# A change to a kernel

A Trainium2 kernel in raw Bass. Each change is traced through the code before it is run; then its result is given, and at the end why.

## The inputs

From the reference program:

~~~python
D_MODEL = 2048
BATCH = 1
SEQ = 256
DEPTH = 1
N_DIFF_HEADS = 8
DIFF_QK_DIM = 64
DIFF_V_DIM = 2 * DIFF_QK_DIM
N_DSA_HEADS = 8
DSA_HEAD_DIM = 128
N_IDX_HEADS = 16
IDX_DIM = 64
INDEX_TOPK = 256
D_FF = ((8 * D_MODEL // 3 + 255) // 256) * 256
ROPE_THETA = 500000.0
ROPE_FRACTION = 4
Q_BLOCK = 128
ADA_CHUNKS = 6
RMS_EPS = 1e-6
DIFF_Q = N_DIFF_HEADS * 2 * DIFF_QK_DIM
DIFF_K = N_DIFF_HEADS * 2 * DIFF_QK_DIM
DIFF_V = N_DIFF_HEADS * DIFF_V_DIM
DSA_Q = N_DSA_HEADS * DSA_HEAD_DIM
DSA_K = DSA_HEAD_DIM
DSA_V = DSA_HEAD_DIM
IDX_Q = N_IDX_HEADS * IDX_DIM
IDX_K = IDX_DIM
IDX_W = N_IDX_HEADS
PROJ_SIZES = (DIFF_Q, DIFF_K, DIFF_V, DSA_Q, DSA_K, DSA_V, IDX_Q, IDX_K, IDX_W)
PROJ_TOTAL = sum(PROJ_SIZES)
MIX_WIDTH = DIFF_V + N_DSA_HEADS * DSA_HEAD_DIM
GRID_W = 64
N_META = 16
EPS = 1e-6
NEG_INF = -1e30
NA_HEADS = 8
NA_HEAD_DIM = 128
NA_WIN_ROWS = 8
NA_WIN_COLS = 16
NA_COL_BLOCK = 16
NA_KEY_COLS = NA_COL_BLOCK + NA_WIN_COLS
MLA_HEADS = 8
MLA_Q_RANK = 512
def setup_inputs(seed=0):
    out = dict(first_inputs(seed))
    for name, value in second_inputs(seed + 1).items():
        if name != "x":
            out[name + "_2"] = value
    return out
def setup_inputs(seed=0):
    import zlib
    import numpy as np
    out = dict(_drawn_inputs(seed))
    spreads = {}
    factors = {'g_ffn_post': 3.429,
     'lambda_q1': 8.0,
     'na_q_g_2': 3.783,
     'na_k_g_2': 3.006,
     'na_meta_bias_2': 11.905,
     'mla_cq_g_2': 4.405,
     'mla_q_g_2': 4.319,
     'mla_k_g_2': 4.763,
     'conv_b_2': 30.433,
     'na_rpb_2': 5.655,
     'na_out_g_2': 2.758,
     'mla_out_g_2': 2.79,
     'ffn_norm_g_2': 4.083}
    for name, (base, spread) in spreads.items():
        noise = np.random.default_rng([zlib.crc32(name.encode()), seed]).standard_normal(out[name].shape)
        drawn = base * np.exp(spread * noise) if base else spread * noise
        out[name] = __import__('jax').numpy.asarray(drawn.astype(out[name].dtype))
    for name, factor in factors.items():
        out[name] = (out[name] * factor).astype(out[name].dtype)
    return out
~~~

## The kernel

This version passes the check below. Parts that the changes do not touch are left out, as marked.

~~~python
from contextlib import ExitStack
import math
import numpy as np
import concourse.bass as bass
from concourse import mybir
from concourse.alu_op_type import AluOpType as ALU
F32 = mybir.dt.float32
F32R = mybir.dt.float32r
I32 = mybir.dt.int32
ACT = mybir.ActivationFunctionType
AX = mybir.AxisListType.X
P = 128
D = 2048
KT = D // P
S = 256
# ... lines 16 to 20 left out
COLS = 512
UK = 4
RAW = 4
SPLIT = 2
# ... lines 25 to 60 left out
def constants():
# ... lines 62 to 85 left out
    p = np.arange(P)
# ... lines 87 to 92 left out
    positions = np.concatenate([META + np.arange(S), [META - 1], np.arange(META - 1)]).astype(np.float32)
# ... lines 94 to 103 left out
FREED_NA = BLOCKS_NA - 11
FREED_OUT2 = BLOCKS_OUT2 - 11
FREED_ALL = BLOCKS_ALL - 22
# ... lines 107 to 112 stand in the diff
UNIT_OUT1 = UNIT_INDEX + 4 * (ADA_OUT1 - ADA_INDEX)
def in1_unit(part, n):
    return 19 * part + (n // 2 * 4 + (3 if n % 2 else 1) if n < 8 else 8 + n)
def in1_width(n):
    return PROJ1 - 10 * COLS if ORDER_IN1[n] == 10 else COLS
# ... lines 118 to 121 left out
def ada_unit_at(s, q):
    if s >= ADA_INDEX:
        return UNIT_INDEX + 4 * (s - ADA_INDEX) + q
    part, half = divmod(s - ADA_IN1, 2)
# ... lines 126 to 131 left out
class Count:
    def __init__(self, at=0):
        self.at, self.i, self.per = at, None, 0
# ... lines 135 to 138 left out
        self.at, self.i = self.start + self.per * times, None
    def value(self, more=0, every=1):
        n = (self.at + more) // every
        return n if self.i is None or not self.per else n + self.i * (self.per // every)
    def rounds(self):
        return self.value(RAW, RAW)
class Chain:
    def __init__(self, eng, sem):
        self.eng, self.sem, self.n = eng, sem, Count()
    def __call__(self, *links):
        for ins in links:
            ins.then_inc(self.sem, 1)
        self.n.at += len(links)
        self.eng.wait_ge(self.sem, self.n.value())
def program(nc, a):
    with ExitStack() as ctx:
# ... lines 155 to 157 left out
        def place(name, shape, dt=F32, at=None):
            size = 4 * int(np.prod(shape[1:]))
            if at is None:
                at, cursor[0] = cursor[0], (cursor[0] + size + 31) // 32 * 32
            return nc.alloc_sbuf_tensor_at(name, shape, dt, offset=at)
# ... lines 163 to 194 left out
        rstd = place("rstd", [P, 4])
# ... lines 196 to 218 left out
        (proj, rope1, posf, causal, vtok, score, relu, selbias, ikk, dout, sheets, turned), end = over(
# ... lines 220 to 222 left out
        assert end <= arena_end, end - arena_end
        vtok_at, sheets_at = arena + 4 * (43 * S + 6 * S + S + 3 * P), end - 12288
        assert vtok_at + 8 * D <= end - 12288 - 4 * 8 * S
# ... lines 226 to 228 left out
        rows_x = place("rows_x", [64, S], at=vtok_at + 4 * 2 * 9 * P)
        (rope_s, rope_c), _ = over(sheets_at, ("rope_s", [P, 2, 2, S]), ("rope_c", [P, 2, 2, S]))
# ... lines 231 to 236 stand in the diff
                                           ("branch_a_ssq", [P, 2, S]))
        branch_f_ssq = place("branch_f_ssq", [P, 2, S], at=x_lo_at + 4 * D)
        res2_ssq = place("res2_ssq", [P, 2, NC], at=arena)
        (proj2, vtok2, sheets2, turned2, na_out, mla_out), end = over(
            arena, ("proj2", [P, 43, N2]), ("vtok2", [P, 3, 8, P]), ("sheets2", [P, 3, 2, N2]),
            ("turned2", [P, 2, 3 * S]), ("na_out", [P, 8, NC]), ("mla_out", [P, 8, NC]))
        assert end <= arena_end, end - arena_end
        sq_wide = place("sq_wide", [P, 7, N2], at=end - 4 * 8 * NC)
        stat2 = place("stat2", [16, 2, N2], at=end - 4 * 2 * 8 * NC - 4 * 2 * 3 * S)
# ... lines 246 to 253 left out
        bank = [ctx.enter_context(nc.psum_tensor(f"bank{i}", [P, COLS], F32)) for i in range(8)]
# ... lines 255 to 262 left out
        tile_done = sem("tile_done")
        bank_freed = sem("bank_freed")
        up_freed = sem("up_freed")
        ada_cols = sem("ada_cols")
        ada_copied = sem("ada_copied")
# ... lines 268 to 281 left out
        n_sq, n_col, n_rstd, n_bc, n_app, n_hi, n_lo = (sem("norm_" + s) for s in (
            "squared", "summed", "rstd", "spread", "applied", "high", "low"))
        r_sin, r_cos, r_sum, r_out = sem("rope_sin"), sem("rope_cos"), sem("rope_summed"), sem("rope_copied")
# ... lines 285 to 310 left out
        norms, at = {}, dict(sq=0, col=0, presum=0, norm=0, group=0, use=0, split=0)
        def norm(name, n, dim, groups, uses, split=False, presum=None, given=None, shared=None, direct=0,
# ... lines 313 to 316 left out
            tiles = 0 if given is not None else sum(len(g) for g in groups) + (shared is not None)
# ... lines 318 to 324 left out
        def g_col(v, rows=P):
            return vec[0:rows, v:v + 1]
        def one(rows=P):
# ... lines 328 to 352 left out
        for part, first_tile in (("na_q0", 0), ("na_q1", 4), ("na_k0", 8), ("na_k1", 12)):
# ... lines 354 to 376 left out
            return bank[1 if g % 2 else 3] if g < 16 else bank[4 * (g % 2) + 3]
        def square_ring(name):
# ... lines 379 to 384 stand in the diff
            if name == "diff":
# ... lines 386 to 391 stand in the diff
            return n["first"][what] + {"norm": 1, "group": len(n["groups"]), "use": len(n["uses"]),
                                       "split": len(n["uses"]), "col": 1 if n["presum"] is not None else
                                       sum(len(g) for g in n["groups"]) + (n["shared"] is not None)}[what]
        def pair(k):
            return rope1[:, k, :].unsqueeze(1).broadcast_to([P, 2, S])
        RA, RB, RM = cst[:, C_RA:C_RA + P], cst[:, C_RB:C_RB + P], cst[0:64, C_RM:C_RM + 64]
        turns1 = [(rows_x[:, :], rope1[0:64, 5, :], rope1[0:64, 4, :], cst[0:64, C_RX:C_RX + 64], None, rows_x[:, :])]
        turns1 += [(x, pair(k + 1), pair(k), rot, None, x) for x, k, rot in (
# ... lines 400 to 403 left out
        def rope_buf(which, ring, src):
            if which == "one":
                b = (rope_s if ring == 0 else rope_c)
# ... lines 407 to 413 stand in the diff
            if buf is rope_s or buf is rope_c:
                v = buf[0:rows, r % 2, :, :]
                return v if len(src.shape) == 3 else buf[0:rows, r % 2, 0, :]
            return buf[0:rows, r % 2, 0:width]
        K16 = [(4 * q, 4) for q in range(4)]
        K_O = K16[2:] + K16[:2]
        K44 = [(4 * q, 4) for q in range(8)] + [(32 + 3 * q, 3) for q in range(4)]
        FOUR = [P] * 4
        TAIL1 = [P, P, PROJ1 - 42 * P]
# ... lines 423 to 431 left out
        def _(sp):
            u = Count()
            def load(src, nk, ncol):
# ... lines 435 to 437 left out
                if u.at >= RAW:
                    sp.wait_ge(raw_free[slot], u.value(0, RAW))
                dst = raw[slot][:, 0:nk * ncol].rearrange("p (k c) -> p k c", k=nk)
                sp.dma_start(dst, src).then_inc(raw_loaded[slot], 16)
# ... lines 442 to 504 left out
            sp.wait_ge(tile_done, 4 + 4 * (BLOCKS_OUT1 + 22 + 4))
# ... lines 506 to 528 left out
        def _(pool):
# ... lines 530 to 539 left out
            def presum(name, src):
                both, n = norms[name]["presum"], norms[name]["n"]
                pool.wait_ge(n_presum, added_up.value())
                chain(pool.tensor_tensor(both[:, 1, 0:n], src, src, ALU.mult))
                pool.tensor_tensor(both[:, 0, 0:n], both[:, 0, 0:n], both[:, 1, 0:n], ALU.add).then_inc(n_presum, 1)
                added_up.at += 1
            def presum_blocks(name, buf, freed):
                n = norms[name]["n"]
                with pool.Fori(0, 3) as i:
                    added_up.enter(i, 4)
                    chain.n.enter(i, 4)
                    for m in range(4):
                        pool.wait_ge(bank_freed, 4 + 4 * freed + i * 4 + m + 1)
# ... lines 553 to 587 left out
            def rotate_cos(which, after):
                steps, first = TURNS[which]
                after()
                for j, (src, _, cos, _, _, _) in enumerate(steps):
                    r = first + j
                    if r >= 2:
                        pool.wait_ge(r_out, r - 1)
                    pool.tensor_tensor(rope_at(rope_buf(which, 1, src), r, src), src, cos,
                                       ALU.mult).then_inc(r_cos, 1)
            def add_branch(name, branch, first):
                for t in range(KT):
# ... lines 599 to 601 left out
                    pool.tensor_tensor(x_res[:, t, 0:S], x_res[:, t, 0:S], branch[:, t, :],
                                       ALU.add).then_inc(added, 1)
            for r, (src, sin, cos, _, _, _) in enumerate(turns1):
                pool.wait_ge(rows_in[r], 16 * (2, 8, 8, 8, 4)[r])
                if r >= 2:
                    pool.wait_ge(r_sum, r - 1)
                    pool.wait_ge(r_out, r - 1)
# ... lines 609 to 624 left out
            pool.wait_ge(tile_done, 4 + 4 * BLOCKS_IN1 + 1)
# ... lines 626 to 629 left out
            pool.wait_ge(tile_done, 4 + 4 * (BLOCKS_OUT1 + 22))
# ... lines 631 to 633 left out
            pool.wait_ge(ada_copied, 24)
# ... lines 635 to 647 left out
            pool.wait_ge(tile_done, 4 + 4 * BLOCKS_IN2)
# ... lines 649 to 653 left out
            rotate_cos("query", lambda: pool.wait_ge(bank_freed, 4 + 4 * (FREED_IN2 + 4)))
            pool.wait_ge(tile_done, 4 + 4 * BLOCKS_UP)
            pool.wait_ge(n_col, norm_end("na_out", "col"))
            presum_heads("mla_out", mla_out, 24, 4)
            pool.wait_ge(r_sum, len(turns1) + 9)
# ... lines 659 to 661 left out
            pool.wait_ge(tile_done, 4 + 4 * BLOCKS_NA + 1)
# ... lines 663 to 666 left out
        def _(act):
            d, su, t, ad, ur = Count(), Count(), Count(4), Count(), Count()
            def split(width=UK * COLS, skip=0, used=0, tiles=None):
# ... lines 670 to 676 stand in the diff
                act.activation(w_hi[ps][:, 0:width], raw[slot][:, 0:width], ACT.Copy).then_inc(hi_ready, 1)
                d.at += 1
# ... lines 679 to 681 left out
            def split_block(units, skip=0, width=UK * COLS, behind=UK * COLS, before=None):
                for j in range(1, units + 1):
                    if before:
                        before(j)
# ... lines 686 to 694 stand in the diff
                with act.Fori(0, times) as i:
                    for c, per in zip(counts, pers):
# ... lines 697 to 700 left out
            def load_pack(j, done):
                for name, row, rows in PACKS[j]:
# ... lines 703 to 707 left out
                    src = a[name].rearrange("a b c -> a (b c)") if len(a[name].shape) == 3 else a[name]
# ... lines 709 to 717 left out
            act.dma_start(pos_i[:, :], a["positions"][0:1, :].broadcast_to([P, S])).then_inc(pos_in, 16)
            for j, name in enumerate(("lambda_q1", "lambda_k1", "lambda_q2", "lambda_k2")):
                act.dma_start(lam_in[:, j, :], a[name][0:1, :].broadcast_to([P, 64])).then_inc(lam_in_s, 16)
# ... lines 721 to 724 left out
            for g in range(KT // 2):
                act.wait_ge(x_turned, g + 1)
                act.activation(x_res[:, 2 * g:2 * g + 2, 0:S], bank[g % 2][:, :].rearrange(
                    "p (t n) -> p t n", t=2), ACT.Copy).then_inc(x_copied, 1)
            def take_row(s):
# ... lines 730 to 734 left out
                act.activation(ada_acc[:, :], bank[7][:, :], ACT.Copy).then_inc(ada_rows, 1)
            def take_columns(s):
                act.wait_ge(ada_cols, s + 1)
                act.activation(mod[:, 4 * ADA_ORDER[s]:4 * ADA_ORDER[s] + 4], bank[7][:, 0:4],
                               ACT.Copy).then_inc(ada_copied, 1)
            def take_ada(sums=bank[4][:, 0:4]):
                act.wait_ge(ada_cols, ad.value(1))
                act.activation(mod[:, bass.ds(ad.value() * 4, 4)], sums, ACT.Copy).then_inc(ada_copied, 1)
# ... lines 743 to 749 left out
            act.dma_start(mbias[:, :, 1:META + 1], src.unsqueeze(0).broadcast_to([P, 8, META])).then_inc(mb_in, 16)
# ... lines 751 to 753 left out
            def sines(first, tables):
                for j, dst in enumerate(tables):
                    act.wait_ge(angle_ready, first + j + 1)
                    act.activation(dst, dst, ACT.Sin).then_inc(rope_ready, 1)
            def square_into(name, j, src):
# ... lines 759 to 763 left out
                act.activation(ring[0:src.shape[0], j % slots, 0:n["n"]], src, ACT.Square).then_inc(n_sq, 1)
# ... lines 765 to 786 left out
            def gather(r, rows, tiles, dst):
                for j in range(4):
                    for g in range(32 // rows):
                        act.dma_start(dst[32 * j + rows * g:32 * j + rows * g + rows, :, :],
                                      proj[64 * g:64 * g + rows, tiles + j:tiles + 8:4, :]).then_inc(rows_in[r], 16)
            def scatter(r, rows, tiles, src, one=None):
                act.wait_ge(r_out, r + 1)
# ... lines 794 to 799 left out
            def rope_rows(n):
                done = {3: 2, 4: 3, 6: 5, 8: 7, 10: 9}
                if n in done:
                    act.wait_ge(bank_freed, 4 + 4 * (33 + done[n]))
# ... lines 804 to 811 left out
                elif n == 7:
                    act.wait_ge(r_out, 1)
# ... lines 814 to 817 left out
                elif n == 8:
                    gather(3, 16, T_DK, rows_d[:, 2:4, :])
                elif n == 9:
                    scatter(1, 16, T_IQ, rows_iq)
                elif n == 10:
                    scatter(2, 16, T_DQ, rows_d[:, 0:2, :])
                    gather(4, 32, T_SQ, rows_sq)
            for u in range(44):
# ... lines 826 to 828 left out
                if part < 3 and n >= 9:
                    highs("attn_pre", 4 * part + 4 + 2 * (n - 9), 4 * part + 6 + 2 * (n - 9))
                if u < 43:
                    ur.at = in1_unit(*divmod(u + 1, 11))
                    split(UK * in1_width((u + 1) % 11), tiles=0)
                if n == 6:
                    take_row(ADA_IN1 + 2 * part)
                if part == 3:
                    rope_rows(n)
                if part == 0:
# ... lines 839 to 849 stand in the diff
            for h in range(16):
                act.wait_ge(i_scored, h + 1)
                if h >= 2:
                    act.wait_ge(i_added, h - 1)
                act.activation(relu[:, h % 2, :], bank[h % 4][:, 0:3 * P], ACT.Relu).then_inc(i_relu, 1)
                if h in (3, 12):
                    take_columns(ADA_INDEX + h // 8)
                elif h == 8:
                    take_row(ADA_INDEX + 1)
# ... lines 859 to 876 left out
            def copy_turned(g):
# ... lines 878 to 883 left out
                if g < 16:
                    act.activation(turned[:, s, 0:3 * P], bank[4 * s + 2][:, 0:3 * P], ACT.Copy).then_inc(h_copied, 1)
                else:
                    act.activation(turned2[:, s, 0:COLS], bank[4 * s + 2][:, :], ACT.Copy)
                    act.activation(turned2[0:META, s, COLS:COLS + S], bank[4 * s + 3][0:META, 0:S],
                                   ACT.Copy).then_inc(h_copied, 1)
            def take_out(g):
                act.wait_ge(h_out, g + 1)
                b, h = out_bank(g), g % 8
                dst, src = {"diff": (dout[:, h, :], b[:, 0:S]), "dsa": (x_hi[:, 8 + h, 0:S], b[:, 0:S]),
                            "na": (na_out[:, h, 0:S], b[:, S:2 * S]),
                            "mla": (mla_out[:, h, 0:S], b[:, S:2 * S])}[kind(g)]
                act.activation(dst, src, ACT.Copy).then_inc(h_taken, 1)
# ... lines 897 to 926 left out
            def take_branch(branch, i, m, ssq):
                if ssq:
                    act.wait_ge(tile_done, t.value(m + 1))
# ... lines 930 to 949 left out
            def mlp1(i, before=None, with_ada=False):
# ... lines 951 to 958 left out
                for m in range(4):
                    act.wait_ge(up_freed, 4 + i * 4 + m + 1)
                    act.activation(hid_hi[:, bass.ds(i * 4 + m, 1), :].rearrange("p a n -> p (a n)"),
                                   gpad[:, m, 0:S], ACT.Copy).then_inc(hid_high, 1)
# ... lines 963 to 966 left out
            act.wait_ge(tile_done, 4 + 4 * (BLOCKS_OUT1 + 22))
# ... lines 968 to 975 left out
            for g in range(KT // 8):
                act.wait_ge(x_turned, 8 + g + 1)
                act.activation(x_res[:, 8 * g:8 * g + 8, S:N2], bank[5 + g % 2][:, 0:8 * META].rearrange(
                    "p (t n) -> p t n", t=8), ACT.Copy).then_inc(x_copied, 1)
# ... lines 980 to 987 left out
            def meta_turned(q):
# ... lines 989 to 991 left out
                act.activation(mrow_t[0:META, 2, :], bank[6][0:META, 16:24], ACT.Copy).then_inc(m_copied, 1)
            def in2_squares(i, name, part=None):
                act.wait_ge(bank_freed, 4 + 4 * (FREED_IN2 - 8 + i))
                squares(name, part=part)
            for i, j in enumerate(ORDER_IN2):
# ... lines 997 to 1008 left out
                tail = in2_width(i) < COLS
# ... lines 1010 to 1013 left out
                if i == 0:
                    act.wait_ge(n_lo, norm_end("mix", "split"))
                    act.dma_start(tmp[0:64, 1, :], a["positions_2"][0:1, :].broadcast_to([64, N2])).then_inc(pos2_in, 16)
            def latents_high():
                for k in range(6):
                    act.wait_ge(n_app, norms["latent"]["first"]["use"] + k + 1)
                    act.activation(x_hi[:, 8 + k, :], latents[k], ACT.Copy).then_inc(lat_high, 1)
            heads(16, 24, latents_high)
            def take_queries(j):
                for m in range(4):
                    rows = 64 if m % 2 else P
                    act.wait_ge(tile_done, t.value(m + 1))
                    square_into("mla_q", 4 * j + m, bank[m][0:rows, 0:N2])
                    act.activation(proj2[0:rows, 4 * j + m, :], bank[m][0:rows, 0:N2], ACT.Identity,
                                   scale=g_col(V_MQR, 64) if m % 2 else g_col(V_MQN)).then_inc(bank_freed, 1)
# ... lines 1029 to 1044 left out
            def out2(_, before=None, prep=False):
                for q in range(2):
# ... lines 1047 to 1049 left out
                    if prep and q == 0:
                        act.wait_ge(bank_freed, 4 + 4 * FREED_UP)
# ... lines 1052 to 1061 left out
            for m in range(4):
                act.wait_ge(bank_freed, 4 + 4 * (FREED_NA + 3) + m + 1)
                square_into("ffn2", m, x_res[:, 12 + m, 0:NC])
            def mlp2(i, before=None):
                split_block(4, before=before)
                for m in range(4):
                    act.wait_ge(hid_low, (i + 11) * 4 + m + 1)
                    act.wait_ge(tile_done, t.value(m + 1))
                    act.activation(gpad[:, m, 0:1], bank[m][:, S:S + 1], ACT.Copy)
                    act.activation(gpad[:, m, 1:S + 1], bank[m][:, 0:S], ACT.Copy).then_inc(bank_freed, 1)
# ... lines 1072 to 1079 left out
                for m in range(4):
                    act.wait_ge(up_freed, 4 + (i + 11) * 4 + m + 1)
                    act.activation(hid_hi[:, bass.ds(i * 4 + m, 1), :].rearrange("p a n -> p (a n)"),
                                   gpad[:, m, 0:S], ACT.Copy).then_inc(hid_high, 1)
# ... lines 1084 to 1092 left out
            for q in range(8):
# ... lines 1094 to 1096 left out
                act.activation(out_tok[:, q % 2, :], bank[4 + q % 2][:, :], ACT.Copy).then_inc(y_copied, 1)
# ... lines 1098 to 1103 left out
        def _(dve):
            d, ur = Count(), Count()
            chain = Chain(dve, dve_chain)
            def rest(width=UK * COLS):
                slot, ps = ur.at % RAW, d.at % SPLIT
                dve.wait_ge(hi_ready, d.value(1))
# ... lines 1110 to 1121 left out
            def ada_unit(q, acc_free):
# ... lines 1123 to 1126 left out
                else:
                    dve.wait_ge(raw_free[(ur.at - 2) % RAW], ur.value(2, RAW))
# ... lines 1129 to 1143 left out
            prod = lam_in[:, 0:4:2, :]
            chain(dve.tensor_tensor(prod, lam_in[:, 0:4:2, :], lam_in[:, 1:4:2, :], ALU.mult))
            dve.tensor_reduce(lamv[:, 0:2], prod, AX, ALU.add).then_inc(lam_summed, 1)
# ... lines 1147 to 1154 left out
            def modulation(lo, hi, blocks_done):
                dve.wait_ge(ada_copied, blocks_done)
                chain(dve.tensor_tensor(mod[:, lo:hi], mod[:, lo:hi], vec[:, lo:hi], ALU.add))
            def modulate_quarter(part):
                dve.wait_ge(ada_copied, 2 * part + 2)
# ... lines 1160 to 1166 left out
            def statistics(name, half=None):
                n = norms[name]
                first, cols, groups = n["first"], n["n"], len(n["groups"])
# ... lines 1170 to 1205 left out
            def apply(name, k0=0, k1=None, add=False):
                n = norms[name]
                first, k1 = n["first"], len(n["uses"]) if k1 is None else k1
                def low(k):
# ... lines 1210 to 1214 left out
                    else:
                        dve.scalar_tensor_tensor(lo, t, shift, hi, ALU.add, ALU.subtract).then_inc(n_lo, 1)
                seen = -1
                for k, use in list(enumerate(n["uses"]))[k0:k1]:
                    g, src, gcol = use[0:3]
                    if g != seen:
                        dve.wait_ge(n_bc, first["group"] + (g | 1 if name == "diff" else g) + 1)
# ... lines 1222 to 1224 left out
                    rows = src.shape[0]
                    dst = tmp[:, (first["split"] + k) % 2, 0:n["n"]] if n["split"] else use[3]
                    dve.scalar_tensor_tensor(dst, src, gcol, spread_row(name, g, rows, n["n"]), ALU.mult,
                                             ALU.mult).then_inc(n_app, 1)
                    if add and k - 1 in DVE_ADDS:
                        dve.wait_ge(n_app, first["use"] + k)
                        dve.tensor_tensor(x_res[:, k - 1, 0:S], x_res[:, k - 1, 0:S], n["uses"][k - 1][1],
                                          ALU.add).then_inc(added_dve, 1)
                    if n["split"] and k > k0:
                        low(k - 1)
# ... lines 1235 to 1240 stand in the diff
            def quarters(name, last=4):
                return lambda q: apply(name, 4 * q, 4 * q + 4) if q < last else None
            def ada_beside(s, q):
# ... lines 1244 to 1251 left out
                for k in range(4):
                    w = raw[at_ % RAW][:, k * COLS:(k + 1) * COLS]
                    c_ = csilu[:, 4 * q + k:4 * q + k + 1]
                    if q == 0 and k == 0:
                        ins = dve.tensor_scalar(acc_beside[:, :], w, c_, None, ALU.mult)
                    else:
                        ins = dve.scalar_tensor_tensor(acc_beside[:, :], w, c_, acc_beside[:, :], ALU.mult, ALU.add)
# ... lines 1259 to 1261 left out
            def add_rows(r):
                src = turns1[r][0]
                dve.wait_ge(r_sum, r + 1)
                dve.wait_ge(r_cos, r + 1)
                dve.tensor_tensor(src, turned_at(r, src), rope_at(rope_c, r, src), ALU.add).then_inc(r_out, 1)
            ur.at = in1_unit(0, 0)
            rest(UK * in1_width(0))
            for u in range(44):
# ... lines 1270 to 1272 left out
                if u < 43:
                    ur.at = in1_unit(*divmod(u + 1, 11))
                    rest(UK * in1_width((u + 1) % 11))
                if u == 11:
                    dve.wait_ge(bank_freed, 4 + 4 * 11)
                if part:
                    tail = in1_width(n) < COLS
# ... lines 1280 to 1292 stand in the diff
            add_rows(3)
            def take_values(first, count, width, dst, meta=None):
                for j in range(count):
# ... lines 1296 to 1299 left out
                    dve.tensor_copy(dst(j), b[:, 0:2 * P].rearrange("p (k c) -> p k c", k=2)).then_inc(v_copied, 1)
            dve.wait_ge(bank_freed, BLOCKS_IN1 * 4 + 4)
# ... lines 1302 to 1434 left out
            dve.wait_ge(bank_freed, 4 + 4 * BLOCKS_OUT1)
            apply("attn_post", add=True)
            statistics("ffn_pre")
            def mlp1(i, before=None, ada_block=None):
# ... lines 1439 to 1444 left out
                for m in range(4):
                    dve.wait_ge(tile_done, (BLOCKS_OUT1 + 2) * 4 + i * 8 + m + 1)
# ... lines 1447 to 1458 left out
            dve.wait_ge(bank_freed, 4 + 4 * (FREED_IN2 - 8))
            apply("ffn_post", add=True)
            statistics("mix")
            def bias_tiles(j0):
                for j in (j0, j0 + 1):
                    dve.wait_ge(bias_turned, j + 1)
                    dst = bias_na[:, :, :, :].rearrange("p h r c -> p (h r) c")[:, 8 * j:8 * j + 8, :]
                    dve.tensor_tensor(dst, bank[4 + j % 2][:, :].rearrange("p (r c) -> p r c", r=8),
                                      cst[:, C_COL:C_COL + 64].unsqueeze(1).broadcast_to([P, 8, 64]),
                                      ALU.add).then_inc(bias_ready, 1)
# ... lines 1469 to 1522 left out
            def rope_sin(r):
                src, sin = (turns2k + turns2q)[r - len(turns1)][0:2]
                dve.wait_ge(r_sum, r - 1)
                dve.tensor_tensor(rope_at(rope_s2, r, src), src, sin, ALU.mult).then_inc(r_sin, 1)
            def rope_add(r):
                src = (turns2k + turns2q)[r - len(turns1)][0]
                dve.wait_ge(r_sum, r + 1)
                dve.wait_ge(r_cos, r + 1)
                dve.tensor_tensor(src, turned_at(r, src), rope_at(rope_c2, r, src), ALU.add).then_inc(r_out, 1)
# ... lines 1532 to 1546 left out
            dve.wait_ge(bank_freed, 4 + 4 * (FREED_IN2 + 4))
# ... lines 1548 to 1583 left out
            def onto_residual(i, m, first, b):
                dve.wait_ge(tile_done, 4 + first + i * 4 + m + 1)
                t_ = (x_res[:, 4 * i + m, 0:b] if isinstance(i, int) else
                      x_res[:, bass.ds(i * 4 + m, 1), 0:b].rearrange("p a n -> p (a n)"))
                dve.tensor_tensor(t_, t_, bank[m][:, 0:b], ALU.add).then_inc(bank_freed, 1)
# ... lines 1589 to 1609 left out
            def mlp2(i, before=None):
# ... lines 1611 to 1617 left out
                for m in range(4):
                    rest()
                    dve.wait_ge(bank_freed, 4 + 4 * FREED_OUT2 + i * 4 + m + 1)
                    t_ = tmp[:, m % 2, 0:S]
# ... lines 1622 to 1630 left out
                for m in range(4):
                    dve.wait_ge(silu_ready, i * 4 + m + 1)
                    dve.wait_ge(tile_done, (BLOCKS_OUT2 + 2) * 4 + i * 8 + m + 1)
# ... lines 1634 to 1648 left out
        def _(pe):
            d, t, up, ur = Count(), Count(), Count(), Count()
            def loop(times, pers, body):
                with pe.Fori(0, times) as i:
                    for c, per in zip((d, t, ur, up), (*pers, 0)[0:4]):
                        c.enter(i, per)
                    body(i)
# ... lines 1656 to 1662 stand in the diff
                    if ready:
                        ready(j)
                    pe.wait_ge(raw_free[ur.at % RAW], ur.rounds())
                    wh, wl_ = (w[ps][:, 0:nk * width].rearrange("p (k c) -> p k c", k=nk) for w in (w_hi, w_lo))
# ... lines 1667 to 1677 stand in the diff
                                pe.wait_ge(n_lo, norms[tile_ready]["first"]["split"] + 4 * j + k + 1)
                            z = j == len(units) - 1 and k == nk - 1
                            pe.matmul(out, wh[:, k, c], hi(k0 + k), start=a0, stop=False)
                            pe.matmul(out, wh[:, k, c], lo(k0 + k), start=False, stop=False)
                            ins = pe.matmul(out, wl_[:, k, c], hi(k0 + k), start=False, stop=z)
                        if j == len(units) - 1:
                            ins.then_inc(tile_done, 1 if m < len(rows) - 1 else 5 - len(rows))
                    if j < len(units) - 1:
                        ins.then_inc(split_used, 1)
                    if last_unit or j < len(units) - 1:
                        d.at += 1
                        ur.at += step(j) if callable(step) else step
                if base:
                    up.at += 4
                else:
                    t.at += 4
            def xs(n):
                return (lambda k: x_hi[:, k, 0:n]), (lambda k: x_lo[:, k, 0:n])
# ... lines 1696 to 1699 left out
            def ada_quarter(s, q):
                if q == 0 and s:
                    pe.wait_ge(ada_copied, s)
# ... lines 1703 to 1735 left out
            def ada_sum(b, out=bank[4]):
                pe.wait_ge(raw_free[(ur.at - 1) % RAW], ur.value(3, RAW))
                pe.wait_ge(ada_copied, b)
# ... lines 1739 to 1741 left out
            def collect(name, part=None):
                n = norms[name]
                first, cols, width, groups = n["first"], n["n"], blocks(n["n"]), len(n["groups"])
# ... lines 1745 to 1760 left out
                else:
# ... lines 1762 to 1769 left out
                    for g, group in enumerate(n["groups"]):
                        for src in group:
# ... lines 1772 to 1775 left out
                            rows, c = src.shape[0], C_BAND + 15 - g
                            pe.matmul(sum_bank(name)[0:groups, 0:cols], cst[0:rows, c:c + groups],
                                      ring[0:rows, (j - first["sq"]) % ring.shape[1], 0:cols],
                                      start=j == first["sq"], stop=j == last).then_inc(n_col, 1)
                            j += 1
                    if n["shared"] is not None:
                        pe.wait_ge(n_sq, j + 1)
                        rows = n["shared"].shape[0]
                        pe.matmul(sum_bank(name)[0:groups, 0:cols], one(rows).broadcast_to([rows, groups]),
                                  ring[0:rows, (j - first["sq"]) % ring.shape[1], 0:cols], start=False,
                                  stop=True).then_inc(n_col, 1)
            def spread(name, g0=0, g1=None):
                n = norms[name]
                first, cols, width, groups = n["first"], n["n"], blocks(n["n"]), len(n["groups"])
                used = [u[0] for u in n["uses"]]
                pe.wait_ge(n_rstd, first["norm"] + 1)
                for g in range(g0, groups if g1 is None else g1):
                    if g >= 4 and name != "diff":
# ... lines 1794 to 1800 stand in the diff
                                        rstd_rows[0:groups, 0:cols], start=True, stop=True)
                    ins.then_inc(n_bc, 1)
            def sums(name):
# ... lines 1804 to 1808 left out
                    if j >= skip:
                        pe.wait_ge(n_lo, n["first"]["split"] + 4 * (j - skip) + 4)
                return ready
# ... lines 1812 to 1823 stand in the diff
            ada_quarter(1, 2)
            ada_quarter(1, 3)
# ... lines 1826 to 1837 stand in the diff
                    s = ADA_IN1 + 2 * part + 1
                    last = ada_unit_at(s, 3)
                    pe.wait_ge(raw_free[last % RAW], last // RAW + 1)
                    pe.wait_ge(ada_copied, s)
                    for j in range(4):
# ... lines 1843 to 1851 stand in the diff
                    ins.then_inc(packs_turned, 1)
            def rotate(which):
                steps, first = TURNS[which]
                for j, (src, _, _, rot, idn, dst) in enumerate(steps):
                    r = first + j
                    pe.wait_ge(r_sin, r + 1)
                    if r >= 2:
                        pe.wait_ge(r_out, r - 1)
                    out = bank[4 + r % 2][0:dst.shape[0], 0:int(np.prod(dst.shape[1:]))]
                    flat = lambda x: x.rearrange("p t n -> p (t n)") if len(x.shape) == 3 else x
                    ins = pe.matmul(out, rot, flat(rope_at(rope_buf(which, 0, src), r, src)), start=True,
                                    stop=idn is None)
                    if idn is not None:
                        pe.wait_ge(r_cos, r + 1)
                        ins = pe.matmul(out, idn, flat(rope_at(rope_buf(which, 1, src), r, src)), start=False,
                                        stop=True)
                    ins.then_inc(r_sum, 1)
            def turn_values(first, tiles, meta, beside=None):
                for j, src in enumerate(tiles):
# ... lines 1871 to 1875 left out
                        pe.transpose(b[0:META, 2 * P:3 * P], src[:, S:N2], ident)
                    for k in range(2):
                        ins = pe.transpose(b[:, P * k:P * k + P], src[:, P * k:P * k + P], ident)
# ... lines 1879 to 1884 stand in the diff
                        lambda j: ada_quarter(ADA_INDEX, j // 3 + 1) if j % 3 == 1 else None)
            pe.wait_ge(r_out, 4)
            for b in range(2):
# ... lines 1888 to 1893 left out
            for h in range(16):
# ... lines 1895 to 1900 left out
                if h == 2:
                    ada_columns(ADA_INDEX)
                elif 4 <= h < 8:
                    ada_quarter(ADA_INDEX + 1, h - 4)
# ... lines 1905 to 2028 left out
            pe.wait_ge(ada_copied, ADA_OUT1)
# ... lines 2030 to 2034 left out
            def mlp1(i, tile_ready=None, ada_block=None):
                dense(K16, FOUR, *xs(S), S, tile_ready=tile_ready, step=1 if ada_block is None else 2)
                if ada_block is not None:
                    pe.wait_ge(up_freed, up.value(4))
# ... lines 2039 to 2072 left out
            def in2_beside(i, q):
# ... lines 2074 to 2095 left out
                elif i == 7 and q == 3:
                    pe.wait_ge(bank_freed, 4 + 4 * (FREED_IN2 - 1))
# ... lines 2098 to 2102 left out
            pe.wait_ge(bank_freed, 4 + 4 * FREED_IN2)
# ... lines 2104 to 2108 left out
            def rotate2(r):
                src, _, _, rot, _, dst = (turns2k + turns2q)[r - len(turns1)]
                pe.wait_ge(r_sin, r + 1)
                pe.wait_ge(r_out, r - 1)
                pe.matmul(turned_at(r, dst), rot, rope_at(rope_s2, r, src), start=True, stop=True).then_inc(r_sum, 1)
# ... lines 2114 to 2137 left out
            def out2_beside(i, q):
# ... lines 2139 to 2143 left out
                if i == 0 and q == 1:
                    pe.wait_ge(bank_freed, 4 + 4 * FREED_UP)
# ... lines 2146 to 2156 left out
                elif i == 3:
                    pe.wait_ge(rq_ready, 1)
                    pe.wait_ge(r_out, R2 + 9)
# ... lines 2160 to 2163 left out
            pe.wait_ge(bank_freed, 4 + 4 * FREED_NA)
# ... lines 2165 to 2178 left out
            pe.wait_ge(bank_freed, 4 + 4 * FREED_ALL)
# ... lines 2180 to 2205 left out
~~~

## The check

Each version is built for the chip and then run in the instruction-level simulator with its race detector on. The run must end, and the outputs must be finite and agree with the reference within bounds. A version can fail by a data race, a semaphore race, a deadlock, NaN or inf, wrong values, a read of memory that it has not written, or a refusal by the build. The simulator fills memory that was never written with NaN and refuses most reads of bytes that still belong to an earlier tile. The race detector takes semaphore waits and drains, with what follows from them, as order. Queue order serves between TensorE's matmuls and transposes, except in the row-tile case below; on another engine it does not order a compute instruction's write after an earlier compute instruction's read, whatever the distance. It also counts as data races, when nothing orders them, two engines on one PSUM bank and 32-partition quadrant, reads included; two matmuls from different row tiles of one tiling mode into one bank and quadrant; and two Pool instructions in which different Q7 cores both read or both write the same 16 partitions, the cores being counted from each operand's start partition. A wait on an engine's compute instruction covers its earlier compute instructions. Most reads of SBUF or PSUM bytes last written under another tensor's name are refused, padding included.

## Change 1, to the kernel above

~~~diff
--- before.py
+++ after.py
@@ -107,6 +107,7 @@
 VEC_LOADS = sum(2 if n in ("mla_q_g_2", "mla_k_g_2") else 1 for p in PACKS[1:] for n, _, _ in p)
 ORDER_IN2 = [0, 1, 2, 3, 6, 7, 4, 5]
 ORDER_IN1 = [10, 8, 9, 0, 1, 2, 3, 6, 7, 4, 5]
+IN1_BANKS = 6
 ADA_ORDER = [0, 4, 1, 5, 2, 6, 3, 7, *range(8, 24)]
 ADA_IN1, ADA_INDEX, ADA_HEADS, ADA_OUT1, ADA_MLP1 = 2, 10, 12, 16, 20
 UNIT_INDEX = 4 * 19
@@ -231,6 +232,7 @@
         xtok = place("xtok", [P, 2, D], at=vtok_at)
         (packs, lam_in, pos_i), _ = over(sheets_at, ("packs", [P, 4, P]), ("lam_in", [P, 4, 64]),
                                          ("pos_i", [P, S], I32))
+        norm_row = place("norm_row", [P, S], at=end - 4 * 2 * 3 * P)
         staged = [place(f"staged{i}", [P, UK * COLS], at=(x_hi_at if i < 4 else arena) + 8192 * (i % 4))
                   for i in range(8)]
         (branch_a, branch_a_ssq), _ = over(arena, ("branch_a", [P, KT, S]),
@@ -379,6 +381,8 @@
             return sq if name == "diff" else sq_wide if norms[name]["n"] == N2 and name != "mix" else sq4
         def column_bank(b):
             return bank[(7, 6, 4)[b]]
+        def in1_bank(u, m):
+            return bank[(4 * u + m) % IN1_BANKS]
         def sum_bank(name):
             return bank[5 if name == "diff" else 7]
         def spread_row(name, g, rows, n):
@@ -386,6 +390,8 @@
                 return bank[4 + g // 2][0:rows, S * (g % 2):S * (g % 2) + n]
             if name == "na_out":
                 return bank[6][0:rows, 0:n]
+            if name == "attn_pre":
+                return (bank[5] if g is None else norm_row)[0:rows, 0:n]
             return bank[5 if len(norms[name]["groups"]) == 1 else 7 - g % 4][0:rows, 0:n]
         def norm_end(name, what):
             n = norms[name]
@@ -407,7 +413,7 @@
                 return b
             return rope_s2 if ring == 0 else rope_c2
         def turned_at(r, dst):
-            b = bank[4 + r % 2][0:dst.shape[0], 0:int(np.prod(dst.shape[1:]))]
+            b = bank[(6, 6, 7, 3)[r] if r < 4 else 4 + r % 2][0:dst.shape[0], 0:int(np.prod(dst.shape[1:]))]
             return b.rearrange("p (t n) -> p t n", t=2) if len(dst.shape) == 3 else b
         def rope_at(buf, r, src):
             rows, width = src.shape[0], int(np.prod(src.shape[1:]))
@@ -670,7 +676,7 @@
                 ur.at += skip
                 slot, ps = ur.at % RAW, d.at % SPLIT
                 act.wait_ge(raw_loaded[slot], ur.rounds() * 16)
-                if tiles is not None and d.at >= SPLIT - 1:
+                if tiles is not None and d.at >= SPLIT:
                     act.wait_ge(tile_done, t.value(tiles))
                 elif used:
                     act.wait_ge(split_used, su.value(used))
@@ -686,9 +692,9 @@
                     w = width if units < 12 or j < 8 else 3 * COLS
                     split(w if j < units else behind, skip(j) if callable(skip) else skip, used=j - 1, tiles=0 if j == 1 else None)
                 su.at += units - 1
-            def take(m, fn, inc=1):
+            def take(m, fn, inc=1, b=None):
                 act.wait_ge(tile_done, t.value(m + 1))
-                fn(bank[m]).then_inc(bank_freed, inc)
+                fn(bank[m] if b is None else b).then_inc(bank_freed, inc)
             def loop(times, pers, body):
                 pers = (pers[0], pers[0] - pers[0] // pers[4], *pers[1:4])
                 counts = (d, su, t, ad, ur)
@@ -839,11 +845,12 @@
                     tail = in1_width(n) < COLS
                     for m, rows in enumerate(TAIL1 if tail else FOUR):
                         take(m, lambda b: act.activation(proj[0:rows, 4 * ORDER_IN1[n] + m, :], b[0:rows, 0:S],
-                                                         ACT.Copy), 2 if tail and m == 2 else 1)
+                                                         ACT.Copy), 2 if tail and m == 2 else 1, in1_bank(u, m))
                 t.at += 4
-                if u == 10:
+                if u == 4:
                     act.wait_ge(lam_summed, 1)
                     act.activation(lamv[:, 2:4], lamv[:, 0:2], ACT.Exp).then_inc(lam_exp, 1)
+                elif u == 13:
                     sines(0, [rope1[:, k, :] for k in range(4)])
             scatter(3, 16, T_DK, rows_d[:, 2:4, :])
             take_row(ADA_INDEX)
@@ -1235,6 +1242,8 @@
                 if n["split"]:
                     low(k1 - 1)
             statistics("attn_pre")
+            dve.wait_ge(n_bc, 1)
+            chain(dve.tensor_copy(norm_row[:, :], spread_row("attn_pre", None, P, S)))
             modulate_quarter(0)
             dve.wait_ge(x_copied, 8)
             apply("attn_pre", 0, 4)
@@ -1280,13 +1289,13 @@
                     for m, rows in enumerate(TAIL1 if tail else FOUR):
                         t_ = proj[0:rows, 4 * ORDER_IN1[n] + m, :]
                         dve.wait_ge(tile_done, 4 + 4 * u + m + 1)
-                        dve.tensor_tensor(t_, t_, bank[m][0:rows, 0:S], ALU.add).then_inc(
+                        dve.tensor_tensor(t_, t_, in1_bank(u, m)[0:rows, 0:S], ALU.add).then_inc(
                             bank_freed, 2 if tail and m == 2 else 1)
                 if part < 3 and n in (8, 9):
                     if n == 8:
                         modulate_quarter(part + 1)
                     apply("attn_pre", 4 * part + 4 + 2 * (n - 8), 4 * part + 6 + 2 * (n - 8))
-                if u == 10:
+                if u == 5:
                     lambdas()
                 if part == 3 and n in (6, 7, 9):
                     add_rows({6: 0, 7: 1, 9: 2}[n])
@@ -1656,7 +1665,7 @@
                     for c in (d, t, ur, up):
                         c.leave(times)
             def dense(units, rows, hi, lo, n, cols=None, width=COLS, step=1, last_unit=True, base=0, ready=None,
-                      bank7=None, tile_ready=None):
+                      bank7=None, tile_ready=None, banks=None, lag=4):
                 cols = cols or [P * m for m in range(len(rows))]
                 for j, (k0, nk) in enumerate(units):
                     ps = d.at % SPLIT
@@ -1667,11 +1676,12 @@
                     for m, r in enumerate(rows):
                         if j == 0:
                             free, c_ = (up_freed, up) if base else (bank_freed, t)
-                            pe.wait_ge(free, c_.value(m + 1))
+                            if lag == 4 or t.at + m >= lag:
+                                pe.wait_ge(free, c_.value(m + 5 - lag))
                             if bank7 is not None and m == 3:
                                 pe.wait_ge(ada_copied, bank7)
                         c = slice(cols[m], cols[m] + r)
-                        out = bank[base + m][0:r, 0:n]
+                        out = (banks(m) if banks else bank[base + m])[0:r, 0:n]
                         for k in range(nk):
                             a0 = j == 0 and k == 0
                             if tile_ready and m == 0:
@@ -1794,7 +1804,7 @@
                         pe.wait_ge(n_app, first["use"] + len([u for u in used if u <= g - 4]))
                     if n["column"]:
                         for b, (b0, bn) in enumerate(width):
-                            ins = pe.matmul(spread_row(name, 0, P, cols)[:, b0:b0 + bn], rstd[0:bn, b:b + 1].broadcast_to([bn, P]),
+                            ins = pe.matmul(spread_row(name, None if name == "attn_pre" else 0, P, cols)[:, b0:b0 + bn], rstd[0:bn, b:b + 1].broadcast_to([bn, P]),
                                             ident[0:bn, 0:bn], start=True, stop=True)
                     else:
                         ins = pe.matmul(spread_row(name, g, P, cols), ident[0:groups, g:g + 1].broadcast_to([groups, P]),
@@ -1812,12 +1822,19 @@
             def rotate_rows(r):
                 src, _, _, rot, _, dst = turns1[r]
                 pe.wait_ge(r_sin, r + 1)
-                if r >= 2:
-                    pe.wait_ge(r_out, r - 1)
+                if r == 3:
+                    pe.wait_ge(bank_freed, 4 + 4 * 43)
+                if r in (1, 3):
+                    pe.wait_ge(r_out, r if r == 1 else 2)
+                if r == 2:
+                    pe.wait_ge(ada_copied, ADA_INDEX)
+                if r == 4:
+                    pe.wait_ge(r_out, 3)
                 flat = rope_at(rope_s, r, src)
                 flat = flat.rearrange("p t n -> p (t n)") if len(flat.shape) == 3 else flat
-                pe.matmul(bank[4 + r % 2][0:dst.shape[0], 0:int(np.prod(dst.shape[1:]))], rot, flat, start=True,
-                          stop=True).then_inc(r_sum, 1)
+                out = turned_at(r, dst)
+                out = out.rearrange("p t n -> p (t n)") if len(out.shape) == 3 else out
+                pe.matmul(out, rot, flat, start=True, stop=True).then_inc(r_sum, 1)
             ada_quarter(1, 0)
             ada_quarter(1, 1)
             spread("attn_pre")
@@ -1826,12 +1843,16 @@
             ada_columns(1)
             for u in range(44):
                 part, n = divmod(u, 11)
+                if u == 0:
+                    pe.wait_ge(tile_done, 4)
+                    pe.wait_ge(bank_freed, 4)
                 if n == 0:
                     pe.wait_ge(n_lo, norms["attn_pre"]["first"]["split"] + 4 * part + 4)
                 if n in (0, 2, 4, 6):
                     ada_quarter(ADA_IN1 + 2 * part, n // 2)
                 ur.at = in1_unit(part, n)
-                dense([K16[part]], TAIL1 if in1_width(n) < COLS else FOUR, *xs(S), S, width=in1_width(n))
+                dense([K16[part]], TAIL1 if in1_width(n) < COLS else FOUR, *xs(S), S, width=in1_width(n),
+                      banks=lambda m: in1_bank(u, m), lag=IN1_BANKS)
                 if n == 6:
                     ada_columns(ADA_IN1 + 2 * part)
                 if n == 7:
@@ -1843,9 +1864,9 @@
                         ins = pe.matmul(bank[7][:, j:j + 1], acc_beside[:, P * j:P * j + P], one(), start=True,
                                         stop=True)
                     ins.then_inc(ada_cols, 1)
-                if part == 3 and n in (5, 6, 8, 10):
-                    rotate_rows({5: 0, 6: 1, 8: 2, 10: 3}[n])
-                if u == 10:
+                if part == 3 and n in (5, 7, 8, 10):
+                    rotate_rows({5: 0, 7: 1, 8: 2, 10: 3}[n])
+                if u == 4:
                     pe.wait_ge(vec_in, 16 * VEC_LOADS)
                     for j in range(3):
                         ins = pe.transpose(bank[6][:, P * j:P * j + P], packs[:, 1 + j, :], ident)
@@ -1879,6 +1900,7 @@
                     ins.then_inc(v_turned, 1)
                     if beside is not None:
                         beside(j)
+            pe.wait_ge(r_out, 3)
             ada_quarter(ADA_INDEX, 0)
             pe.wait_ge(bank_freed, BLOCKS_IN1 * 4 + 4)
             turn_values(0, [proj[:, T_DV + h, :] for h in range(8)] + [proj[:, T_SV, :]], False,
~~~

### Trace

1. The hunks in order:
- `IN1_BANKS = 6`, a new constant.
- `norm_row` [P, 256], 1024 bytes at `end - 3072`.
- `in1_bank(u, m)` is `bank[(4u+m) % 6]`.
- `spread_row("attn_pre")` becomes bank 5 for g None, else `norm_row`.
- `turned_at` moves r = 0..3 to banks 6, 6, 7, 3.
- `split` waits `tile_done` from `d.at >= 2`, formerly 1.
- `take` gets a bank argument, used for in1.
- The ACT Exp moves from u 10 to u 4, `sines` to u 13.
- DVE waits `n_bc` and copies bank 5 to `norm_row`; its adds read `in1_bank`; `lambdas()` moves from u 10 to u 5.
- `dense` gets `banks` and `lag`.
- `spread` writes bank 5 for attn_pre.
- `rotate_rows` gets new banks and waits, with r = 1 moved from n 6 to n 7.
- PE at u 0 waits `tile_done` 4 and `bank_freed` 4; packs turn at u 4; a wait `r_out` 3 precedes `ada_quarter(ADA_INDEX, 0)`.

2. `norm_row` placement. `turned` is the last tensor of its `over`, [P, 2, 384], 3072 bytes, so `norm_row` is its first 1024 bytes. Do early overlays reach it? `sheets_at = end - 12288`. `packs`, `lam_in` and `pos_i` take 2048 + 1024 + 1024 = 4096 bytes; `rope_s` and `rope_c` take 8192 bytes. `norm_row` starts at `sheets_at + 9216`, above both. `xtok` ends below `end - 12288`. `turned` is written by `copy_turned`, in the heads phase; the last `apply("attn_pre", ...)` is at u 31. The name order is `norm_row` written, read, then `turned` written before being read.

3. The copy. PE writes two [128, 128] pieces into bank 5, columns 0..255, and increments `n_bc` on the last. DVE waits `n_bc` 1, and `chain(dve.tensor_copy(norm_row[:, :], ...))` waits for its own completion before `apply` reads it. This is legal: fp32, one PSUM source, SBUF output. The constant 1 requires attn_pre to own group 0; the norm declarations are left out, but this is the first statistics call. Is bank 5 overwritten while DVE reads it? Tile 5 (u 1, m 1) is its first in1 writer. At u 0 PE waits `n_lo`, incremented by DVE after the chained copy, which orders the two.

4. Bank rotation, with i = 4u+m. For i < 6 there is no per-tile wait, only the u 0 waits for the initial 4; banks 0 and 1 are covered by DVE's wait `x_copied` 8 ahead of the `n_lo` that PE waits for at u 0, and banks 2 to 5 have no other printed live user. For i = 6 (u 1, m 2), bank 0: PE waits `bank_freed >= 4+2-1 = 5`, the initial 4 plus tile 0. For i = 90 (u 22, m 2): waits 89 = 4 + 85, so tiles 0..84 are free, and i-6 = 84. For i = 175: waits 174, tile 169 free. The tail block has three tiles but its m 2 increments by 2, and `tile_done` gets 5-3 = 2, so the counts hold.

5. Can different engines' increments meet one `bank_freed` wait? ACT frees part 0 up to 48; DVE begins at u 11 only after `bank_freed` 4+44 = 48. The increments are serial. On `tile_done`, the initial 4 are forced before dense 0 by PE's new wait, so ACT's `take` wait for 5 in u 0 cannot be met otherwise. Could that wait hang? ACT's former split waited for the same 4, and the first tile is counted as 5, so the initial four do not come from dense 0. Their source is left out.

6. `split` with threshold 2. At u 0, `d.at` is 1, `w_hi[1]` is written without a wait, and no previous block used ps 1. At u 1 `d.at` is 2, ps 0, and the wait is `tile_done >= 8`, block 0 complete, the last reader of ps 0. DVE's `w_lo` follows `hi_ready`. Later uses have large `d.at` and do not change.

7. Lambdas and packs. PE turns packs into bank 6 after dense 4; bank 6 is outside the rotation. ACT's Exp follows its u 4 takes; DVE's `lambdas()` comes at u 5 after `rest` for block 6. ACT splits block 6 in u 5 after the Exp. No cycle appears. The body of `lambdas` and the place of the pack loads are left out. `sines` at u 13 still precedes the part 3 rotations by far, and consumers wait on `rope_ready`.

8. Rotations r 0 and r 1. r 0 at u 38 writes bank 6. DVE's `add_rows(0)` at u 39 waits `r_sum` 1 and increments `r_out`. r 1 after dense 40 waits `r_out` 1, then reuses bank 6. Could DVE be stuck? At u 39 it needs `rest` 40, tiles of block 39, `r_cos` 1 and what `ada_beside` waits for, none of which needs r 1. At u 40 it needs `r_sum` 2, which follows. ACT's `scatter(1)` at u 42 waits `r_out` 2, given at u 40.

9. r 2 at u 41 writes bank 7 after `ada_copied` 10. Part 3's stages are s 8 and 9, so ten copies mean the last bank 7 columns were read. Can ACT deliver the tenth while PE waits? The place of `take_columns(9)` is left out. In part 0, DVE's `modulate_quarter(1)` at u 8 waits 4 copies, and ACT's `highs` at u 9 depends on it, so the corresponding copy lies before `highs` at u 9. The same place in part 3 is at most the start of u 42, which needs split 42 (block 40 done) and `rope_rows(8)` (`bank_freed` through block 39). PE and DVE supply both. The next bank 7 writer, `ada_quarter(ADA_INDEX, 0)`, waits `r_out` 3, after `add_rows(2)` at u 42.

10. r 3 at u 43 writes bank 3. Block 43's tiles 172..175 lie in banks 4, 5, 0, 1; the last bank 3 tile is 171, block 42. The wait `bank_freed` 4+172 = 176 covers it. DVE frees block 42 before `add_rows(2)`, so that has no cycle. Who writes bank 3 before `add_rows(3)` reads it? `turn_values` runs before the `r_out` 4 wait and its bank choice is left out; scoring banks `h % 4` come after that wait. No printed line shows a conflict. r 4 keeps bank 4; its place is left out, but PE waits `bank_freed` `BLOCKS_IN1*4 + 4` before `turn_values`.

11. Pool buffers: `rope_at` is indexed by `r % 2`, and Pool waits `r_sum` and `r_out` at r-1 from r 2 on, so reuse stays ordered. The default `lag=4` yields the old `value(m+1)` for all other dense calls.

12. No printed line gives a failure. The riskiest accesses are bank 3 in r 3, whose write is closed by `bank_freed` 176 while the later `turn_values` bank is unseen, and bank 5's reuse, closed by the `n_lo` wait. The forecast is a pass; a PSUM race in bank 3 would be the most likely alternative.

Verdict before the run: it passes the check (chance of passing: 75 in 100).

### Result

The version passed the check. It also gave the right result on a Trainium2 chip.

## Why change 1 passed

A near version failed with a semaphore race:

~~~text
SemaphoreRace: Activation (I-1892) increments semaphore 121:bank_freed from 4 to 5 and is not ordered after PE (I-7647)'s wait for it >= 1, which can be met by Pool (I-1042) (incremented it to 4) and also by this update: on hardware the wait may pass after either.
~~~

From that version to this one:

~~~diff
--- before.py
+++ after.py
@@ -414,5 +414,5 @@
             return rope_s2 if ring == 0 else rope_c2
         def turned_at(r, dst):
-            b = bank[(6, 6, 7, 6)[r] if r < 4 else 4 + r % 2][0:dst.shape[0], 0:int(np.prod(dst.shape[1:]))]
+            b = bank[(6, 6, 7, 3)[r] if r < 4 else 4 + r % 2][0:dst.shape[0], 0:int(np.prod(dst.shape[1:]))]
             return b.rearrange("p (t n) -> p t n", t=2) if len(dst.shape) == 3 else b
         def rope_at(buf, r, src):
@@ -677,5 +677,5 @@
                 slot, ps = ur.at % RAW, d.at % SPLIT
                 act.wait_ge(raw_loaded[slot], ur.rounds() * 16)
-                if tiles is not None and d.at >= SPLIT - 1:
+                if tiles is not None and d.at >= SPLIT:
                     act.wait_ge(tile_done, t.value(tiles))
                 elif used:
@@ -1677,5 +1677,5 @@
                         if j == 0:
                             free, c_ = (up_freed, up) if base else (bank_freed, t)
-                            if lag == 4 or t.at + m + 5 > lag:
+                            if lag == 4 or t.at + m >= lag:
                                 pe.wait_ge(free, c_.value(m + 5 - lag))
                             if bank7 is not None and m == 3:
@@ -1823,4 +1823,6 @@
                 src, _, _, rot, _, dst = turns1[r]
                 pe.wait_ge(r_sin, r + 1)
+                if r == 3:
+                    pe.wait_ge(bank_freed, 4 + 4 * 43)
                 if r in (1, 3):
                     pe.wait_ge(r_out, r if r == 1 else 2)
@@ -1842,4 +1844,7 @@
             for u in range(44):
                 part, n = divmod(u, 11)
+                if u == 0:
+                    pe.wait_ge(tile_done, 4)
+                    pe.wait_ge(bank_freed, 4)
                 if n == 0:
                     pe.wait_ge(n_lo, norms["attn_pre"]["first"]["split"] + 4 * part + 4)
@@ -1896,4 +1901,5 @@
                     if beside is not None:
                         beside(j)
+            pe.wait_ge(r_out, 3)
             ada_quarter(ADA_INDEX, 0)
             pe.wait_ge(bank_freed, BLOCKS_IN1 * 4 + 4)
~~~

The easiest place to break was the changed wait in `dense`. `bank_freed` starts with 4 from Pool; ACT's first increment takes it to 5 after tile 0.

With `lag` 6, the near version's `t.at + m + 5 > lag` skips tiles 0 and 1 and first waits at tile 2, for `c_.value(m + 5 - lag)` = 1. By then tile 0 has been issued, so ACT may already be freeing it. Pool's update and ACT's both satisfy `>= 1`. The message names this: ACT's increment from 4 to 5, Pool's to 4, PE's wait `>= 1`. That I-7647 is the wait at tile 2 follows from the value 1.

Two hunks remove it. `pe.wait_ge(bank_freed, 4)` at u 0 runs before any in1 matmul, when only Pool's update can have met it; ACT's take of tile 0 follows that matmul. And `t.at + m >= lag` drops the waits for 1, 3 and 4: the next is tile 6's wait for 5, which Pool's 4 alone cannot meet.

The original kernel was protected by its wait `value(m + 1)` = 1 at tile 0, ahead of the first matmul. The deciding rule, that a wait must not be satisfiable by different unordered increments, comes from the message; the check only lists a semaphore race as a failure.

The trace in hindsight. The trace reached the pass on mostly sound reasons. Step 4 decided it: the u 0 waits, then tile 6 waiting for 5. Step 5 put the right question, but weighed only ACT against DVE on `bank_freed`; it did not weigh the pair that raced in the near version, Pool's initial 4 against ACT's 5, and argued about an initial 4 only on `tile_done`, another semaphore. Step 9's place of `take_columns(9)`, step 10's banks of `turn_values`, step 7's body of `lambdas` and the origin of the initial `tile_done` 4 rested on left-out lines; the pass shows no fault there in the simulator, and the chip run gave the right result.

To carry over. When a change widens a bank rotation and drops the earliest per-tile waits, check that each increment which the first remaining wait on the free count does not count is ordered after that wait or after the increments that it counts.
